# A change to a kernel

A Trainium2 kernel in Tile for eight cores. Each change is traced through the code before it is run; then its result is given, and at the end why.

## The inputs

From the reference program:

~~~python
D_MODEL = 1024
BATCH = 1
SEQ = 1024
DEPTH = 1
D_PLE = 256
HEAD_DIM = 64
ROPE_DIM = HEAD_DIM // 4
ROPE_THETA = 500000.0
N_HEADS_A = 8
N_HEADS_B = 8
WIDTH_A = N_HEADS_A * HEAD_DIM
WIDTH_B = N_HEADS_B * HEAD_DIM
N_IDX_HEADS = 8
IDX_DIM = 64
TOPK_MAX = 256
Q_BLOCK = 128
EPS = 1e-6
NEG = -1e30
SPLITS = (WIDTH_A, HEAD_DIM, HEAD_DIM, WIDTH_A,
          N_IDX_HEADS * IDX_DIM, IDX_DIM, N_IDX_HEADS,
          WIDTH_B, WIDTH_B, WIDTH_B, N_HEADS_B, WIDTH_B)
D_IN = sum(SPLITS)
kernel_name = "hybrid_dsa_fox_gated_block"
_drawn_inputs = setup_float32
def setup_float32(seed: int = 0) -> dict:
    key = jax.random.key(0)
    ks = jax.random.split(key, 14)
    f32 = jnp.float32
    nrm = lambda k, shape, fan_in: jax.random.normal(k, shape, f32) * (fan_in ** -0.5)
    x = jax.random.normal(ks[0], (BATCH, SEQ, D_MODEL), f32)
    p = jax.random.normal(ks[1], (DEPTH, BATCH, SEQ, D_PLE), f32)
    w_in = nrm(ks[2], (DEPTH, D_MODEL, D_IN), D_MODEL)
    b_forget = jax.random.uniform(ks[3], (DEPTH, N_HEADS_B), f32, 1.0, 5.0)
    w_branch_a = nrm(ks[4], (DEPTH, WIDTH_A, D_MODEL), WIDTH_A)
    w_branch_b = nrm(ks[5], (DEPTH, WIDTH_B, D_MODEL), WIDTH_B)
    w_merge = nrm(ks[6], (DEPTH, D_MODEL, 2 * D_MODEL), D_MODEL)
    w_out = nrm(ks[7], (DEPTH, D_MODEL, D_MODEL), D_MODEL)
    g_pre = 1.0 + 0.02 * jax.random.normal(ks[8], (DEPTH, D_MODEL), f32)
    g_post = 1.0 + 0.02 * jax.random.normal(ks[9], (DEPTH, D_MODEL), f32)
    w_ple = nrm(ks[10], (DEPTH, D_PLE, D_MODEL), D_PLE)
    w_ple_gate = nrm(ks[11], (DEPTH, D_MODEL, D_MODEL), D_MODEL)
    g_ple = 1.0 + 0.02 * jax.random.normal(ks[12], (DEPTH, D_MODEL), f32)
    return {"x": x, "p": p, "w_in": w_in, "b_forget": b_forget,
            "w_branch_a": w_branch_a, "w_branch_b": w_branch_b, "w_merge": w_merge,
            "w_out": w_out, "g_pre": g_pre, "g_post": g_post, "w_ple": w_ple,
            "w_ple_gate": w_ple_gate, "g_ple": g_ple}
def setup_float32(seed=0):
    import zlib
    import numpy as np
    out = dict(_drawn_inputs(seed))
    spreads = {}
    factors = {'g_post': 14.755, 'g_ple': 20.0}
    for name, (base, spread) in spreads.items():
        noise = np.random.default_rng([zlib.crc32(name.encode()), seed]).standard_normal(out[name].shape)
        drawn = base * np.exp(spread * noise) if base else spread * noise
        out[name] = __import__('jax').numpy.asarray(drawn.astype(out[name].dtype))
    for name, factor in factors.items():
        out[name] = (out[name] * factor).astype(out[name].dtype)
    return out
def setup_inputs():
    return {k: jnp.asarray(v).astype(jnp.bfloat16) for k, v in setup_float32(0).items()}
~~~

## The kernel

This version passes the check below. Parts that the changes do not touch are left out, as marked.

~~~python
import numpy as np
import ml_dtypes
import concourse.bass as bass
from concourse import mybir
from concourse.dve_ops import TENSOR_TENSOR_REDUCE_ADD_MAX
BF = mybir.dt.bfloat16
F32 = mybir.dt.float32
ALU = mybir.AluOpType
ACT = mybir.ActivationFunctionType
AX = mybir.AxisListType
G8 = [list(range(8))]
NEG = -1e30
NITER = 24
NROUND = 7
SPAN = 1.3
LIM = 400.0
TGT = 255.5
def input_shard_spec():
    m = ("core_a", "core_b", "hbm")
    return {
        "x": (None, m, None),
        "p": (None, None, m, None),
        "w_merge": (None, None, m),
    }
# ... lines 25 to 37 left out
def _consts():
# ... lines 39 to 41 left out
    tri = np.where(q[None, :] <= q[:, None], 0.0, NEG).astype(ml_dtypes.bfloat16)
# ... lines 43 to 53 left out
    sc = np.sqrt(np.pi - 1.0) / 512
# ... lines 55 to 71 left out
    c["steptab"] = st
    c["upper"] = (q[:, None] <= q[None, :]).astype(np.float32)
    d = np.zeros((8, 8), np.float32)
    d[np.arange(8), np.arange(8)] = 1.0
    c["delta"] = d
    return c
def kernel(tc, ins, outs):
    nc = tc.nc
    out = outs[0]
    C = {k: nc.inline_tensor(v, name="cst_" + k) for k, v in _consts().items()}
    pid = nc.sync.partition_id()
    w_in = ins["w_in"][0].rearrange("(t k) c -> k t c", k=128)
    PE, DVE = mybir.EngineType.PE, mybir.EngineType.DVE
    with tc.sbuf_pool(name="sb", bufs=1) as sb, tc.psum_pool(name="ps", bufs=2) as ps:
        T = lambda shape, dt, name, **kw: sb.tile(shape, dt, name=name, **kw)
        def mm_tile(name):
            return ps.tile([128, 1024], F32, name=name, tag="mm", bufs=2)
        def sm_tile(name):
            return ps.tile([128, 512], F32, name=name, tag="sm", bufs=2)
        def tp_tile(name):
            return ps.tile([128, 1024], BF, name=name, tag="tp", bufs=2)
        xt = T([128, 1024], BF, "xt")
        nc.sync.dma_start(xt[:], ins["x"][0])
        gpre = T([128, 1024], BF, "gpre")
        nc.scalar.dma_start(gpre[:], ins["g_pre"][0].partition_broadcast(128))
        ident = T([128, 128], BF, "ident")
        nc.scalar.dma_start(ident[:], C["ident"][:, :])
        wown = T([128, 8, 1232], BF, "wown", tag="wown")
        widx = wown[:, :, 640:1232]
        wqkv = wown[:, :, 0:640]
        nc.sync.dma_start(widx[:, :, 512:584], w_in[:, :, 1664:1736])
        nc.sync.dma_start(widx[:, :, 584:592], w_in[:, :, 3272:3280])
        for a in range(2):
            nc.sync.dma_start(widx[:, 4 * a:4 * a + 4, 0:512], w_in[:, 4 * a:4 * a + 4, 1152:1664])
        nc.sync.dma_start(wqkv[:, :, 512:640], w_in[:, :, 512:640])
        rope = T([128, 16], F32, "rope")
        nc.sync.dma_start(rope[:], C["rope"][bass.ds(pid * 128, 128), :])
        nc.sync.dma_start(wqkv[:, :, 0:512], w_in[:, :, 0:512])
        cmask = T([128, 1024], BF, "cmask")
        nc.sync.dma_start(cmask[:], C["cmask"][:, bass.ds(896 - pid * 128, 1024)])
        rowtab = T([128, 16], F32, "rowtab")
        nc.sync.dma_start(rowtab[:], C["rowtab"][bass.ds(pid * 128, 128), :])
        steptab = T([128, 32], F32, "steptab")
        nc.sync.dma_start(steptab[:], C["steptab"][:, :])
        wqk = T([128, 8, 128], BF, "wqk")
        nc.sync.dma_start(wqk[:, :, 0:64], w_in[:, :, bass.ds(pid * 64 + 1736, 64)])
        nc.sync.dma_start(wqk[:, :, 64:128], w_in[:, :, bass.ds(pid * 64 + 2248, 64)])
        wrow = T([128, 8, 448], BF, "wrow", tag="wrow")
        nc.sync.dma_start(wrow[:, :, 0:256], ins["w_merge"][0].rearrange("(t k) c -> k t c", k=128))
        nc.sync.dma_start(wrow[:, :, 256:320], w_in[:, :, bass.ds(pid * 64 + 640, 64)])
        nc.sync.dma_start(wrow[:, :, 320:384], w_in[:, :, bass.ds(pid * 64 + 3280, 64)])
        nc.sync.dma_start(wrow[:, :, 384:448], w_in[:, :, bass.ds(pid * 64 + 2760, 64)])
        bfg = T([128, 8], BF, "bfg")
        nc.scalar.dma_start(bfg[:], ins["b_forget"][0].partition_broadcast(128))
        upper = T([128, 128], F32, "upper")
        nc.sync.dma_start(upper[:], C["upper"][:, :])
        tri = T([128, 128], BF, "tri")
        nc.sync.dma_start(tri[:], C["tri"][:, :])
        triT = T([128, 128], BF, "triT")
        nc.sync.dma_start(triT[:], C["triT"][:, :])
        delta = T([8, 8], F32, "delta")
        nc.sync.dma_start(delta[:], C["delta"][:, :])
        ones_f = T([128, 128], F32, "ones_f")
        nc.gpsimd.memset(ones_f[:], 1.0)
        ones_b = T([128, 1], BF, "ones_b")
        nc.gpsimd.memset(ones_b[:], 1.0)
        mhalf = T([128, 1], F32, "mhalf")
        nc.gpsimd.memset(mhalf[:], -0.5)
        phalf = T([128, 1], F32, "phalf")
        nc.gpsimd.memset(phalf[:], 0.5)
        junka = T([128, 1024], BF, "junka")
        junkv = T([128, 1024], BF, "junkv")
        def rstd_of(ssq, scale, name):
            ms = T([128, 1], F32, name + "_ms")
            nc.vector.tensor_scalar(ms[:], ssq[:], scale, 1e-6, ALU.mult, ALU.add)
            r = T([128, 1], F32, name + "_r")
            nc.gpsimd.tensor_tensor(r[:], ms[:], mhalf[:], ALU.pow)
            return r
        def transpose_rows(dst, src, n, name, eng):
            t = tp_tile(name)
            for k in range(n):
                nc.tensor.transpose(t[:, k * 128:(k + 1) * 128], src[:, k * 128:(k + 1) * 128], ident[:])
            if eng == "a":
                nc.scalar.copy(dst, t[:, 0:n * 128].rearrange("p (a b) -> p a b", b=128))
            else:
                nc.vector.tensor_copy(dst, t[:, 0:n * 128].rearrange("p (a b) -> p a b", b=128))
        def alltoall(dst, src, stream, pat="R p S f -> S p R f"):
            with tc.collective(replica_groups=G8, shared_outs=[dst], sems=1, stream=stream) as cc:
                (recv,) = cc.sems
                inc = cc.remote_dma_broadcast_einops(dst, src, remote_sem=recv, rearrange=pat)
                cc.wait_inc(recv, inc, acquire=[dst])
        def allgather(dst, src, stream, pat="R p f -> S p R f"):
            with tc.collective(replica_groups=G8, shared_outs=[dst], sems=1, stream=stream) as cc:
                (recv,) = cc.sems
                inc = cc.remote_dma_broadcast_einops(dst, src, remote_sem=recv, repeat=pat)
                cc.wait_inc(recv, inc, acquire=[dst])
        ssq = T([128, 1], F32, "ssq")
        nc.scalar.activation(junka[:], xt[:], ACT.Square, accum_out=ssq[:])
        rpre = rstd_of(ssq, 1.0 / 1024, "pre")
        y = T([128, 1024], F32, "y", tag="fA")
        nc.vector.scalar_tensor_tensor(y[:], xt[:], rpre[:], gpre[:], ALU.mult, ALU.mult)
        hi = T([128, 1024], BF, "hi", tag="s_hi")
        nc.scalar.copy(hi[:], y[:])
        lo = T([128, 1024], BF, "lo", tag="s_lo")
        nc.vector.tensor_sub(lo[:], y[:], hi[:])
        hT = T([128, 8, 128], BF, "hT", tag="s_hT")
        lT = T([128, 8, 128], BF, "lT", tag="s_lT")
        transpose_rows(hT[:], hi, 8, "tph", "v")
        transpose_rows(lT[:], lo, 8, "tpl", "a")
        hall = T([128, 8, 8, 128], BF, "hall", tag="hall")
        k1 = T([128, 8, 256], BF, "k1", tag="k1")
        k2f = T([128, 8, 106], F32, "k2f")
        k2 = k2f[:].bitcast(BF)
        def rope_apply(qf, nh, name):
            cosb = rope[:, 0:8].unsqueeze(1).broadcast_to([128, nh, 8])
            sinb = rope[:, 8:16].unsqueeze(1).broadcast_to([128, nh, 8])
            t = T([128, 4, nh, 8], F32, name)
            x1, x2 = qf[:, :, 0:8], qf[:, :, 8:16]
            nc.vector.tensor_tensor(t[:, 0], x1, cosb, ALU.mult)
            nc.vector.tensor_tensor(t[:, 1], x2, sinb, ALU.mult)
            nc.vector.tensor_tensor(t[:, 2], x2, cosb, ALU.mult)
            nc.vector.tensor_tensor(t[:, 3], x1, sinb, ALU.mult)
            nc.vector.tensor_tensor(x1, t[:, 0], t[:, 1], ALU.subtract)
            nc.vector.tensor_tensor(x2, t[:, 2], t[:, 3], ALU.add)
        with tc.collective(replica_groups=G8, shared_outs=[hall[:], k1[:], k2f[:]], sems=3, stream="h") as cc:
            sh, s1, s2 = cc.sems
            pki = sm_tile("pki")
            for k in range(8):
                nc.tensor.matmul(pki[:, 0:80], hT[:, k], widx[:, k, 512:592], start=(k == 0), stop=False)
            for k in range(8):
                nc.tensor.matmul(pki[:, 0:80], lT[:, k], widx[:, k, 512:592], start=False, stop=(k == 7))
            kif = T([128, 1, 64], F32, "kif")
            nc.vector.tensor_copy(kif[:, 0], pki[:, 0:64])
            wi = T([128, 8], F32, "wi")
            nc.vector.tensor_scalar(wi[:], pki[:, 64:72], float(512 ** -0.5), None, ALU.mult)
            rope_apply(kif, 1, "ropek")
            kdup = T([128, 3, 2, 64], BF, "kdup")
            nc.vector.tensor_copy(kdup[:, 0], kif[:].broadcast_to([128, 2, 64]))
            nc.vector.tensor_sub(kdup[:, 1], kif[:].broadcast_to([128, 2, 64]), kdup[:, 0])
            tk = tp_tile("tk")
            for k in range(2):
                nc.tensor.transpose(tk[:, k * 128:(k + 1) * 128], kdup[:, k].rearrange("p a b -> p (a b)"), ident[:])
            kp1 = T([128, 256], BF, "kp1")
            nc.vector.tensor_copy(kp1[:], tk[:, 0:256])
            i1 = cc.remote_dma_broadcast_einops(k1[:], kp1[:], remote_sem=s1, repeat="R p f -> S p R f")
            ih = cc.remote_dma_broadcast_einops(hall[:].rearrange("p r t f -> p r (t f)"), hT[:].rearrange("p t f -> p (t f)"), remote_sem=sh, repeat="R p f -> S p R f")
            pq = mm_tile("pq")
            for k in range(8):
                nc.tensor.matmul(pq[:, 0:512], hT[:, k], widx[:, k, 0:512], start=(k == 0), stop=False)
            for k in range(8):
                nc.tensor.matmul(pq[:, 0:512], lT[:, k], widx[:, k, 0:512], start=False, stop=(k == 7))
            qif = T([128, 8, 64], F32, "qif", tag="qif")
            nc.scalar.copy(qif[:].rearrange("p a b -> p (a b)"), pq[:, 0:512])
            rope_apply(qif, 8, "ropei")
            qis = T([128, 8, 2, 64], BF, "qis", tag="qis")
            nc.scalar.copy(qis[:, :, 0], qif[:])
            nc.vector.tensor_sub(qis[:, :, 1], qif[:], qis[:, :, 0])
            qiT = T([128, 8, 128], BF, "qiT")
            transpose_rows(qiT[:], qis[:].rearrange("p a b c -> p (a b c)"), 8, "tqi", "a")
            cc.wait_inc(sh, ih, acquire=[hall[:]])
            cc.wait_inc(s1, i1, acquire=[k1[:]])
            pk = mm_tile("pk")
            for k in range(8):
                nc.tensor.matmul(pk[:, 512:640], hT[:, k], wqkv[:, k, 512:640], start=(k == 0), stop=(k == 7))
            for k in range(8):
                nc.tensor.matmul(pk[:, 0:512], hT[:, k], wqkv[:, k, 0:512], start=(k == 0), stop=(k == 7))
            qaf = T([128, 9, 64], F32, "qaf")
            nc.scalar.copy(qaf[:].rearrange("p a b -> p (a b)"), pk[:, 0:576])
            kp2f = T([128, 106], F32, "kp2f")
            kp2 = kp2f[:].bitcast(BF)
            fbz = T([128, 8], F32, "fbz")
            nc.vector.tensor_tensor(fbz[:], pki[:, 72:80], bfg[:], ALU.add)
            az = T([128, 8], F32, "az")
            nc.scalar.activation(az[:], fbz[:], ACT.Abs)
            nc.scalar.activation(az[:], az[:], ACT.Exp, scale=-1.0)
            nc.scalar.activation(az[:], az[:], ACT.Ln, bias=1.0)
            nc.vector.scalar_tensor_tensor(kp2f[:, 98:106], fbz[:], 0.0, az[:], ALU.min, ALU.subtract)
            nc.gpsimd.memset(kp2[64:128, 0:128], 1.0)
            nc.gpsimd.memset(kp2[:, 192:196], 1.0)
            nc.vector.tensor_copy(kp2[:, 128:192], pk[:, 576:640])
            rope_apply(qaf, 9, "ropea")
            sqa = T([128, 9, 64], BF, "sqa")
            nc.scalar.activation(sqa[:], qaf[:], ACT.Square)
            na = T([128, 9], F32, "na")
            nc.vector.tensor_reduce(na[:], sqa[:], AX.X, ALU.add)
            nc.vector.tensor_reduce(kp2[:, 193:194], na[:], AX.X, ALU.max)
            nc.vector.tensor_copy(kdup[:, 2], qaf[:, 8].unsqueeze(1).broadcast_to([128, 2, 64]))
            tk2 = tp_tile("tk2")
            nc.tensor.transpose(tk2[:, 0:128], kdup[:, 2].rearrange("p a b -> p (a b)"), ident[:])
            nc.vector.tensor_copy(kp2[0:64, 0:128], tk2[0:64, 0:128])
            i2 = cc.remote_dma_broadcast_einops(k2f[:], kp2f[:], remote_sem=s2, repeat="R p f -> S p R f")
            cc.wait_inc(s2, i2, acquire=[k2f[:]])
        def late(shape, name, src):
            t = T(shape, BF, name)
            idx = (slice(0, 1),) + (0,) * (len(shape) - 2) + (slice(0, 1),)
            nc.gpsimd.tensor_copy(t[idx], k2[0:1, 0, 192:193])
            nc.sync.dma_start(t[:], src)
            return t
        wbb = late([128, 4, 1024], "wbb", ins["w_branch_b"][0].rearrange("(t k) c -> k t c", k=128))
        wba = late([128, 4, 1024], "wba", ins["w_branch_a"][0].rearrange("(t k) c -> k t c", k=128))
        pt = late([128, 256], "pt", ins["p"][0, 0])
        wple = late([128, 2, 1024], "wple", ins["w_ple"][0].rearrange("(t k) c -> k t c", k=128))
        wout = late([128, 8, 1024], "wout", ins["w_out"][0].rearrange("(t k) c -> k t c", k=128))
        gpost = late([128, 1024], "gpost", ins["g_post"][0].partition_broadcast(128))
        gple = late([128, 1024], "gple", ins["g_ple"][0].partition_broadcast(128))
        wgate = late([128, 8, 1024], "wgate", ins["w_ple_gate"][0].rearrange("(t k) c -> k t c", k=128))
        sc = T([128, 1024], F32, "sc", tag="fA")
        racc = T([128, 8], F32, "racc")
        rj = T([128, 8], F32, "rj")
        for j in range(2):
            for h in range(8):
                pi = ps.tile([128, 512], F32, name="pi", tag="sm", bufs=2)
                nc.tensor.matmul(pi[:], qiT[:, h], k1[:, 4 * j:4 * j + 4, 0:128], start=True, stop=False)
                nc.tensor.matmul(pi[:], qiT[:, h], k1[:, 4 * j:4 * j + 4, 128:256], start=False, stop=True)
                rl = T([128, 512], F32, "rl", bufs=3)
                if j == 0:
                    nc.scalar.activation(rl[:], pi[:], ACT.Relu, accum_out=racc[:, h:h + 1])
                else:
                    nc.scalar.activation(rl[:], pi[:], ACT.Relu)
                dst = sc[:, j * 512:(j + 1) * 512]
                prev = cmask[:, j * 512:(j + 1) * 512] if h == 0 else dst
                nc.vector.scalar_tensor_tensor(dst, rl[:], wi[:, h:h + 1], prev, ALU.mult, ALU.add)
            if j == 0:
                am = T([128, 8], F32, "am")
                mu = T([128, 1], F32, "mu")
                nc.vector.tensor_tensor_reduce(am[:], racc[:], wi[:], 1.0, 0.0, ALU.mult, ALU.add, accum_out=mu[:])
                vq = T([128, 1], F32, "vq")
                nc.vector.tensor_tensor_reduce(rj[:], am[:], am[:], 1.0, 0.0, ALU.mult, ALU.add, accum_out=vq[:])
                sdr = T([128, 1], F32, "sdr")
                nc.gpsimd.tensor_tensor(sdr[:], vq[:], phalf[:], ALU.pow)
                lo0 = T([128, 1], F32, "lo0")
                nc.vector.scalar_tensor_tensor(lo0[:], mu[:], rowtab[:, 0:1], rowtab[:, 2:3], ALU.mult, ALU.add)
                nc.vector.scalar_tensor_tensor(lo0[:], sdr[:], rowtab[:, 1:2], lo0[:], ALU.mult, ALU.add)
                w0 = T([128, 1], F32, "w0")
                nc.vector.tensor_scalar(w0[:], sdr[:], rowtab[:, 3:4], None, ALU.mult)
                nlo0 = T([128, 1], F32, "nlo0")
                nc.vector.tensor_scalar(nlo0[:], lo0[:], -1.0, None, ALU.mult)
                wtab = T([128, 24], F32, "wtab")
                nc.vector.tensor_scalar(wtab[:], steptab[:, 0:24], w0[:], None, ALU.mult)
                tt = T([128, NROUND + 1, 2], F32, "tt")
                nc.vector.tensor_scalar(tt[:, 0], wtab[:, 8:10], lo0[:], None, ALU.add)
        dd = T([128, 1024], F32, "dd", tag="fB")
        for i in range(NROUND):
            cs = T([128, 2], F32, "cs", bufs=2)
            nc.vector.tensor_scalar(junkv[:], sc[:], tt[:, i, 0:1], -256.0, ALU.is_lt, ALU.add, accum_out=cs[:, 0:1])
            nc.scalar.activation(junka[:], sc[:], ACT.Sign, scale=-1.0, bias=tt[:, i, 1:2], accum_out=cs[:, 1:2])
            if i in (1, 2):
                hh = slice((i - 1) * 512, i * 512)
                nc.scalar.activation(dd[:, hh], sc[:, hh], ACT.Identity, bias=nlo0[:])
            hs = T([128, 1], F32, "hs", bufs=2)
            gj = T([128, 2], F32, "gj", bufs=2)
            nc.vector.tensor_scalar(gj[:], cs[:], 512.25, 0.0, ALU.is_le, ALU.add, accum_out=hs[:])
            wb = wtab[:, i:i + 1].broadcast_to([128, 2])
            base = T([128, 2], F32, "base", bufs=2)
            if i < NROUND - 1:
                nc.gpsimd.tensor_tensor(base[:], tt[:, i, 0:1].broadcast_to([128, 2]), wtab[:, 10 + 2 * i:12 + 2 * i], ALU.add)
                nc.vector.scalar_tensor_tensor(tt[:, i + 1], wb, hs[:], base[:], ALU.mult, ALU.add)
            else:
                nc.vector.scalar_tensor_tensor(tt[:, i + 1], wb, hs[:], tt[:, i, 0:1].broadcast_to([128, 2]), ALU.mult, ALU.add)
        tm_ = tt[:, NROUND, 0:1]
# ... lines 332 to 348 left out
        qaT = T([72, 8, 128], BF, "qaT")
        nc.gpsimd.memset(qaT[64:72], 0.0)
        tqa = tp_tile("tqa")
        for h in range(8):
            nc.tensor.transpose(tqa[0:64, h * 128:(h + 1) * 128], qab[:, h], ident[:])
        nc.scalar.copy(qaT[0:64], tqa[0:64].rearrange("p (a b) -> p a b", b=128))
        lfa = k2f[:, :, 98:106]
        lx = T([128, 8, 8], F32, "lx")
        nc.gpsimd.memset(lx[:, 0], 0.0)
        for r in range(1, 8):
            nc.gpsimd.tensor_tensor(lx[:, r], lx[:, r - 1], lfa[:, r - 1], ALU.add)
        pc = ps.tile([128, 512], F32, name="pc", tag="tp", bufs=2)
        nc.tensor.matmul(pc[:, 0:64].rearrange("p (a b) -> p a b", b=8), upper[:], lfa, start=True, stop=False)
        nc.tensor.matmul(pc[:, 0:64], ones_f[:], lx[:].rearrange("p a b -> p (a b)"), start=False, stop=True)
        csel = T([128, 8, 8], F32, "csel")
        nc.vector.tensor_tensor(csel[:], pc[:, 0:64].rearrange("p (a b) -> p a b", b=8), rowtab[:, 8:16].unsqueeze(1).broadcast_to([128, 8, 8]), ALU.mult)
        kaug = T([128, 8, 7], BF, "kaug")
        qaug = T([128, 8, 7], BF, "qaug")
        nc.gpsimd.memset(kaug[:], 1.0)
        nc.gpsimd.memset(qaug[:, :, 0:3], 1.0)
        nc.gpsimd.memset(qaug[:, :, 6:7], 0.0)
        cpos = T([128, 8], F32, "cpos")
        nc.vector.tensor_reduce(cpos[:], csel[:], AX.X, ALU.add)
        for i in range(3):
            nc.vector.tensor_copy(qaug[:, :, 3 + i], cpos[:])
            nc.vector.tensor_scalar(kaug[:, :, i], qaug[:, :, 3 + i], -1.0, None, ALU.mult)
            if i < 2:
                nc.vector.tensor_sub(cpos[:], cpos[:], qaug[:, :, 3 + i])
        def aug_to(dst, src, name):
            t = tp_tile(name)
            for r in range(8):
                nc.tensor.transpose(t[0:7, r * 128:(r + 1) * 128], src[:, r], ident[:])
            nc.vector.tensor_copy(dst[64:71], t[0:7])
        qT = T([71, 1024], BF, "qT")
        kT = T([71, 1024], BF, "kT")
        aug_to(kT, kaug, "tka")
        aug_to(qT, qaug, "tqa2")
        pn = ps.tile([128, 512], F32, name="pn", tag="tp", bufs=2)
        for j in range(2):
            pj = sm_tile("pj")
            for k in range(8):
                nc.tensor.matmul(pj[:], wqk[:, k], hall[:, 4 * j:4 * j + 4, k], start=(k == 0), stop=(k == 7))
            nc.scalar.mul(qT[0:64, j * 512:(j + 1) * 512], pj[0:64], 0.125)
            nc.vector.tensor_copy(kT[0:64, j * 512:(j + 1) * 512], pj[64:128])
            sq = T([128, 512], BF, "sq", bufs=2)
            nc.scalar.activation(sq[:], pj[:], ACT.Square)
            for r in range(4):
                nc.tensor.matmul(pn[:, 4 * j + r:4 * j + r + 1], sq[:, r * 128:(r + 1) * 128], ones_b[:], start=True, stop=True)
        send1 = T([128, 8, 320], BF, "send1")
        sgb = T([128, 8, 64], BF, "sgb")
        vaug = T([128, 8, 65], BF, "vaug")
        nc.gpsimd.memset(vaug[:, :, 64:65], 1.0)
        for r in range(0, 8, 2):
            pr = ps.tile([128, 2, 512], F32, name="pr", tag="mm", bufs=2)
            for q in range(2):
                for k in range(8):
                    nc.tensor.matmul(pr[:, q, 0:448], hall[:, r + q, k], wrow[:, k], start=(k == 0), stop=(k == 7))
            th = T([128, 2, 128], F32, "th", bufs=2)
            rr = slice(r, r + 2)
            nc.scalar.activation(send1[:, rr, 0:256], pr[:, :, 0:256], ACT.Tanh, scale=0.5)
            nc.scalar.activation(th[:], pr[:, :, 256:384], ACT.Tanh, scale=0.5)
            nc.vector.scalar_tensor_tensor(send1[:, rr, 256:320], th[:, :, 0:64], 1.0, pr[:, :, 256:320], ALU.add, ALU.mult)
            nc.vector.scalar_tensor_tensor(sgb[:, rr], th[:, :, 64:128], 1.0, pr[:, :, 320:384], ALU.add, ALU.mult)
            nc.vector.tensor_copy(vaug[:, rr, 0:64], pr[:, :, 384:448])
        recv1 = T([128, 8, 320], BF, "recv1")
        alltoall(recv1[:], send1[:], "m")
        ca = T([128, 8], F32, "ca")
        tA = T([128, 1], F32, "tA")
        nc.vector.tensor_scalar(ca[:], k2[:, :, 193], LIM, 0.0, ALU.is_gt, ALU.add, accum_out=tA[:])
        cf = T([128, 8], F32, "cf")
        tF = T([128, 1], F32, "tF")
        nc.vector.tensor_scalar(cf[:], pn[:, 0:8], LIM, 0.0, ALU.is_gt, ALU.add, accum_out=tF[:])
        nc.vector.tensor_add(tA[:], tA[:], tF[:])
        pf = sm_tile("pf")
        nc.tensor.matmul(pf[0:1, 0:1], ones_f[:, 0:1], tA[:], start=True, stop=False)
        nc.tensor.matmul(pf[0:1, 0:1], ones_f[:, 0:1], badt[:], start=False, stop=True)
        flag = T([1, 1], mybir.dt.int32, "flag")
        nc.vector.tensor_copy(flag[:], pf[0:1, 0:1])
        vflag = nc.values_load(flag[0:1, 0:1], engines=[PE, DVE], min_val=0, max_val=1 << 16)
        with tc.If(vflag > 0):
            rmax = T([128, 1], F32, "rmax")
            rmin = T([128, 1], F32, "rmin")
            nc.vector.tensor_reduce(rmax[:], sc[:], AX.X, ALU.max)
            nc.vector.scalar_tensor_tensor(md[:], cmask[:], -2.0, sc[:], ALU.mult, ALU.add)
            nc.vector.tensor_reduce(rmin[:], md[:], AX.X, ALU.min)
            rng = T([128, 1], F32, "rng")
            nc.vector.tensor_sub(rng[:], rmax[:], rmin[:])
            steps = T([128, NITER + 1], F32, "steps")
            for i in range(NITER + 1):
                nc.vector.tensor_scalar(steps[:, i:i + 1], rng[:], 1.01 / 2 ** (i + 1), None, ALU.mult)
            tb = T([128, 1], F32, "tb")
            nc.vector.scalar_tensor_tensor(tb[:], rng[:], -0.005, rmin[:], ALU.mult, ALU.add)
# ... lines 441 to 443 left out
            for i in range(NITER):
                nc.vector.tensor_scalar(junkv[:], sc[:], tb[:], 0.0, ALU.is_ge, ALU.add, accum_out=cnt[:])
                nc.vector.tensor_scalar(gs[:], cnt[:], 255.5, steps[:, i:i + 1], ALU.is_ge, ALU.mult)
                nxt = i + 1 if i < NITER - 1 else i
                nc.vector.scalar_tensor_tensor(tb[:], gs[:], tb[:], steps[:, nxt:nxt + 1], ALU.add, ALU.subtract)
            nc.vector.tensor_scalar(maskb[:], sc[:], tb[:], NEG, ALU.is_lt, ALU.mult)
            ma = T([128, 8], F32, "ma")
            for h in range(8):
# ... lines 452 to 495 left out
        oa = mm_tile("oa")
        id4 = ident[:].unsqueeze(1).broadcast_to([128, 4, 128])
        for b in range(8):
            pTa = T([128, 1024], BF, "pTa", bufs=3)
            for j in range(2):
                pl = sm_tile("pa")
                nc.tensor.matmul(pl[:], k2[0:72, b, 0:128], qaT[:, 4 * j:4 * j + 4], start=True, stop=False)
                nc.tensor.matmul(pl[:], maskb[:, b * 128:(b + 1) * 128], id4, start=False, stop=True)
                nc.scalar.activation(pTa[:, j * 512:(j + 1) * 512], pl[:], ACT.Exp)
            for h in range(8):
                bank = (h // 4) * 512 + (h % 4) * 65
                nc.tensor.matmul(oa[:, bank:bank + 65], pTa[:, h * 128:(h + 1) * 128], k2[:, b, 128:193], start=(b == 0 and h % 4 == 0), stop=(b == 7), skip_group_check=True)
        oav = oa[:].rearrange("p (a c) -> p a c", a=2)[:, :, 0:260].rearrange("p a (h d) -> p a h d", d=65)
        rda = T([128, 2, 4, 1], F32, "rda")
        nc.vector.reciprocal(rda[:], oav[:, :, :, 64:65])
        ga = T([128, 512], BF, "ga")
        for a in range(2):
            gt = T([128, 4, 64], F32, "gt", bufs=2)
            nc.vector.tensor_tensor(gt[:], oav[:, a, :, 0:64], rda[:, a].broadcast_to([128, 4, 64]), ALU.mult)
            nc.vector.tensor_tensor(ga[:, a * 256:(a + 1) * 256].rearrange("p (h d) -> p h d", d=64), gt[:], recv1[:, a * 4:a * 4 + 4, 256:320], ALU.mult)
        pT2 = T([128, 2, 128], BF, "pT2")
        transpose_rows(pT2[:], pt, 2, "tpp", "v")
        ee = T([128, 1024], F32, "ee", tag="wrow")
        ag = T([128, 1024], F32, "ag")
        for j in range(2):
            ple = sm_tile("ple")
            for k in range(2):
                nc.tensor.matmul(ple[:], pT2[:, k], wple[:, k, j * 512:(j + 1) * 512], start=(k == 0), stop=(k == 1))
            nc.vector.tensor_copy(ee[:, j * 512:(j + 1) * 512], ple[:])
        xT = T([128, 8, 128], BF, "xT", tag="qis")
        transpose_rows(xT[:], xt, 8, "txt", "v")
        for j in range(2):
            pag = sm_tile("pag")
            for k in range(8):
                nc.tensor.matmul(pag[:], xT[:, k], wgate[:, k, j * 512:(j + 1) * 512], start=(k == 0), stop=(k == 7))
            nc.vector.tensor_copy(ag[:, j * 512:(j + 1) * 512], pag[:])
        gbT = T([128, 4, 128], BF, "gbT")
# ... lines 533 to 546 left out
        ua = T([128, 4, 256], F32, "ua", tag="fC")
        u = T([128, 1024], BF, "u", tag="s_hi")
        uT = T([128, 8, 128], BF, "uT", tag="s_hT")
        pyv = pya[:].rearrange("p (c f) -> p c f", f=256)
        H = [slice(0, 512), slice(512, 1024)]
        def half_T(dst, src, j, name, eng):
            t = tp_tile(name)
            for k in range(4):
                nc.tensor.transpose(t[:, k * 128:(k + 1) * 128], src[:, j * 512 + k * 128:j * 512 + (k + 1) * 128], ident[:])
            v = t[:, 0:512].rearrange("p (a b) -> p a b", b=128)
            if eng == "a":
                nc.scalar.copy(dst[:, 4 * j:4 * j + 4], v)
            else:
                nc.vector.tensor_copy(dst[:, 4 * j:4 * j + 4], v)
        for j in range(2):
# ... lines 562 to 579 left out
        for kh in range(2):
            for j in range(2):
                for k in range(4 * kh, 4 * kh + 4):
                    nc.tensor.matmul(pg[:, H[j]], tbT[:, k], wgate[:, k, H[j]], start=(k == 0), stop=(k == 7))
        def rstd2(ssq, scale, eps, name):
            ms = T([128, 1], F32, name + "_ms")
            nc.vector.tensor_add(ms[:], ssq[:, 0:1], ssq[:, 1:2])
            nc.vector.tensor_scalar(ms[:], ms[:], scale, eps, ALU.mult, ALU.add)
            r = T([128, 1], F32, name + "_r")
            nc.gpsimd.tensor_tensor(r[:], ms[:], mhalf[:], ALU.pow)
            return r
# ... lines 591 to 612 left out
~~~

## The check

Each version is built for the chip and then run in the instruction-level simulator with its race detector on. The run must end, and the outputs must be finite and agree with the reference within bounds. A version can fail by a data race, a semaphore race, a deadlock, NaN or inf, wrong values, a read of memory that it has not written, or a refusal by the build. The simulator fills memory that was never written with NaN and refuses most reads of bytes that still belong to an earlier tile. Tile gives a tile its slot at its first write; tiles of one tag take their slots in the order in which the code first writes them, while other ready work may be reordered; a deadlock over slots is found when the kernel is built. The race detector takes semaphore waits and drains, with what follows from them, as order. Queue order serves between TensorE's matmuls and transposes, except in the row-tile case below; on another engine it does not order a compute instruction's write after an earlier compute instruction's read, whatever the distance. It also counts as data races, when nothing orders them, two engines on one PSUM bank and 32-partition quadrant, reads included; two matmuls from different row tiles of one tiling mode into one bank and quadrant; and two Pool instructions in which different Q7 cores both read or both write the same 16 partitions, the cores being counted from each operand's start partition. A wait on an engine's compute instruction covers its earlier compute instructions. Most reads of SBUF or PSUM bytes last written under another tensor's name are refused, padding included.

## Change 1, to the kernel above

~~~diff
--- before.py
+++ after.py
@@ -92,45 +92,38 @@
             return ps.tile([128, 1024], BF, name=name, tag="tp", bufs=2)
         xt = T([128, 1024], BF, "xt")
         nc.sync.dma_start(xt[:], ins["x"][0])
-        gpre = T([128, 1024], BF, "gpre")
-        nc.scalar.dma_start(gpre[:], ins["g_pre"][0].partition_broadcast(128))
         ident = T([128, 128], BF, "ident")
         nc.scalar.dma_start(ident[:], C["ident"][:, :])
+        gp8 = T([8, 128], BF, "gp8")
+        nc.scalar.dma_start(gp8[:], ins["g_pre"][0].rearrange("(t k) -> t k", k=128))
         wown = T([128, 8, 1232], BF, "wown", tag="wown")
         widx = wown[:, :, 640:1232]
         wqkv = wown[:, :, 0:640]
         nc.sync.dma_start(widx[:, :, 512:584], w_in[:, :, 1664:1736])
         nc.sync.dma_start(widx[:, :, 584:592], w_in[:, :, 3272:3280])
+        rope = T([128, 16], F32, "rope")
+        nc.sync.dma_start(rope[:], C["rope"][bass.ds(pid * 128, 128), :])
         for a in range(2):
             nc.sync.dma_start(widx[:, 4 * a:4 * a + 4, 0:512], w_in[:, 4 * a:4 * a + 4, 1152:1664])
-        nc.sync.dma_start(wqkv[:, :, 512:640], w_in[:, :, 512:640])
-        rope = T([128, 16], F32, "rope")
-        nc.sync.dma_start(rope[:], C["rope"][bass.ds(pid * 128, 128), :])
-        nc.sync.dma_start(wqkv[:, :, 0:512], w_in[:, :, 0:512])
+        bfg = T([128, 8], BF, "bfg")
+        nc.scalar.dma_start(bfg[:], ins["b_forget"][0].partition_broadcast(128))
         cmask = T([128, 1024], BF, "cmask")
         nc.sync.dma_start(cmask[:], C["cmask"][:, bass.ds(896 - pid * 128, 1024)])
         rowtab = T([128, 16], F32, "rowtab")
         nc.sync.dma_start(rowtab[:], C["rowtab"][bass.ds(pid * 128, 128), :])
+        nc.sync.dma_start(wqkv[:, :, 512:640], w_in[:, :, 512:640])
+        nc.sync.dma_start(wqkv[:, :, 0:512], w_in[:, :, 0:512])
         steptab = T([128, 32], F32, "steptab")
         nc.sync.dma_start(steptab[:], C["steptab"][:, :])
         wqk = T([128, 8, 128], BF, "wqk")
         nc.sync.dma_start(wqk[:, :, 0:64], w_in[:, :, bass.ds(pid * 64 + 1736, 64)])
         nc.sync.dma_start(wqk[:, :, 64:128], w_in[:, :, bass.ds(pid * 64 + 2248, 64)])
-        wrow = T([128, 8, 448], BF, "wrow", tag="wrow")
-        nc.sync.dma_start(wrow[:, :, 0:256], ins["w_merge"][0].rearrange("(t k) c -> k t c", k=128))
-        nc.sync.dma_start(wrow[:, :, 256:320], w_in[:, :, bass.ds(pid * 64 + 640, 64)])
-        nc.sync.dma_start(wrow[:, :, 320:384], w_in[:, :, bass.ds(pid * 64 + 3280, 64)])
-        nc.sync.dma_start(wrow[:, :, 384:448], w_in[:, :, bass.ds(pid * 64 + 2760, 64)])
-        bfg = T([128, 8], BF, "bfg")
-        nc.scalar.dma_start(bfg[:], ins["b_forget"][0].partition_broadcast(128))
         upper = T([128, 128], F32, "upper")
         nc.sync.dma_start(upper[:], C["upper"][:, :])
+        wrow = T([128, 8, 448], BF, "wrow", tag="wrow")
+        delta = T([8, 8], F32, "delta")
         tri = T([128, 128], BF, "tri")
-        nc.sync.dma_start(tri[:], C["tri"][:, :])
         triT = T([128, 128], BF, "triT")
-        nc.sync.dma_start(triT[:], C["triT"][:, :])
-        delta = T([8, 8], F32, "delta")
-        nc.sync.dma_start(delta[:], C["delta"][:, :])
         ones_f = T([128, 128], F32, "ones_f")
         nc.gpsimd.memset(ones_f[:], 1.0)
         ones_b = T([128, 1], BF, "ones_b")
@@ -165,19 +158,35 @@
                 (recv,) = cc.sems
                 inc = cc.remote_dma_broadcast_einops(dst, src, remote_sem=recv, repeat=pat)
                 cc.wait_inc(recv, inc, acquire=[dst])
+        identf = T([128, 128], F32, "identf")
+        nc.gpsimd.tensor_copy(identf[:], ident[:])
+        tg8 = tp_tile("tg8")
+        nc.tensor.transpose(tg8[:, 0:8], gp8[:], ident[0:8, 0:8])
+        gcol = T([128, 8], F32, "gcol")
+        nc.vector.tensor_copy(gcol[:], tg8[:, 0:8])
+        tpx = tp_tile("tpx")
+        for k in range(8):
+            nc.tensor.transpose(tpx[:, k * 128:(k + 1) * 128], xt[:, k * 128:(k + 1) * 128], ident[:])
+        tpx3 = tpx[:].rearrange("p (a b) -> p a b", b=128)
         ssq = T([128, 1], F32, "ssq")
         nc.scalar.activation(junka[:], xt[:], ACT.Square, accum_out=ssq[:])
-        rpre = rstd_of(ssq, 1.0 / 1024, "pre")
-        y = T([128, 1024], F32, "y", tag="fA")
-        nc.vector.scalar_tensor_tensor(y[:], xt[:], rpre[:], gpre[:], ALU.mult, ALU.mult)
-        hi = T([128, 1024], BF, "hi", tag="s_hi")
-        nc.scalar.copy(hi[:], y[:])
-        lo = T([128, 1024], BF, "lo", tag="s_lo")
-        nc.vector.tensor_sub(lo[:], y[:], hi[:])
+        y = T([128, 8, 128], F32, "y", tag="fA")
         hT = T([128, 8, 128], BF, "hT", tag="s_hT")
         lT = T([128, 8, 128], BF, "lT", tag="s_lT")
-        transpose_rows(hT[:], hi, 8, "tph", "v")
-        transpose_rows(lT[:], lo, 8, "tpl", "a")
+        for j in range(2):
+            c = slice(4 * j, 4 * j + 4)
+            nc.vector.tensor_tensor(y[:, c], tpx3[:, c], gcol[:, c].unsqueeze(2).broadcast_to([128, 4, 128]), ALU.mult)
+            nc.scalar.copy(hT[:, c], y[:, c])
+            nc.vector.tensor_sub(lT[:, c], y[:, c], hT[:, c])
+        rpre = rstd_of(ssq, 1.0 / 1024, "pre")
+        rdiag = T([128, 128], F32, "rdiag")
+        nc.vector.tensor_scalar(rdiag[:], identf[:], rpre[:], None, ALU.mult)
+        prb = sm_tile("prb")
+        nc.tensor.matmul(prb[:, 0:128], ones_f[:], rdiag[:], start=True, stop=True)
+        hN = T([128, 8, 128], BF, "hN", tag="s_hi")
+        nc.vector.tensor_tensor(hN[:], y[:], prb[:, 0:128].unsqueeze(1).broadcast_to([128, 8, 128]), ALU.mult)
+        xT = T([128, 8, 128], BF, "xT", tag="xT")
+        nc.scalar.copy(xT[:], tpx3[:])
         hall = T([128, 8, 8, 128], BF, "hall", tag="hall")
         k1 = T([128, 8, 256], BF, "k1", tag="k1")
         k2f = T([128, 8, 106], F32, "k2f")
@@ -201,9 +210,9 @@
             for k in range(8):
                 nc.tensor.matmul(pki[:, 0:80], lT[:, k], widx[:, k, 512:592], start=False, stop=(k == 7))
             kif = T([128, 1, 64], F32, "kif")
-            nc.vector.tensor_copy(kif[:, 0], pki[:, 0:64])
+            nc.vector.tensor_scalar(kif[:, 0], pki[:, 0:64], rpre[:], None, ALU.mult)
             wi = T([128, 8], F32, "wi")
-            nc.vector.tensor_scalar(wi[:], pki[:, 64:72], float(512 ** -0.5), None, ALU.mult)
+            nc.vector.tensor_scalar(wi[:], pki[:, 64:72], rpre[:], float(512 ** -0.5), ALU.mult, ALU.mult)
             rope_apply(kif, 1, "ropek")
             kdup = T([128, 3, 2, 64], BF, "kdup")
             nc.vector.tensor_copy(kdup[:, 0], kif[:].broadcast_to([128, 2, 64]))
@@ -214,14 +223,14 @@
             kp1 = T([128, 256], BF, "kp1")
             nc.vector.tensor_copy(kp1[:], tk[:, 0:256])
             i1 = cc.remote_dma_broadcast_einops(k1[:], kp1[:], remote_sem=s1, repeat="R p f -> S p R f")
-            ih = cc.remote_dma_broadcast_einops(hall[:].rearrange("p r t f -> p r (t f)"), hT[:].rearrange("p t f -> p (t f)"), remote_sem=sh, repeat="R p f -> S p R f")
+            ih = cc.remote_dma_broadcast_einops(hall[:].rearrange("p r t f -> p r (t f)"), hN[:].rearrange("p t f -> p (t f)"), remote_sem=sh, repeat="R p f -> S p R f")
             pq = mm_tile("pq")
             for k in range(8):
                 nc.tensor.matmul(pq[:, 0:512], hT[:, k], widx[:, k, 0:512], start=(k == 0), stop=False)
             for k in range(8):
                 nc.tensor.matmul(pq[:, 0:512], lT[:, k], widx[:, k, 0:512], start=False, stop=(k == 7))
             qif = T([128, 8, 64], F32, "qif", tag="qif")
-            nc.scalar.copy(qif[:].rearrange("p a b -> p (a b)"), pq[:, 0:512])
+            nc.scalar.mul(qif[:].rearrange("p a b -> p (a b)"), pq[:, 0:512], rpre[:])
             rope_apply(qif, 8, "ropei")
             qis = T([128, 8, 2, 64], BF, "qis", tag="qis")
             nc.scalar.copy(qis[:, :, 0], qif[:])
@@ -236,11 +245,11 @@
             for k in range(8):
                 nc.tensor.matmul(pk[:, 0:512], hT[:, k], wqkv[:, k, 0:512], start=(k == 0), stop=(k == 7))
             qaf = T([128, 9, 64], F32, "qaf")
-            nc.scalar.copy(qaf[:].rearrange("p a b -> p (a b)"), pk[:, 0:576])
+            nc.scalar.mul(qaf[:].rearrange("p a b -> p (a b)"), pk[:, 0:576], rpre[:])
             kp2f = T([128, 106], F32, "kp2f")
             kp2 = kp2f[:].bitcast(BF)
             fbz = T([128, 8], F32, "fbz")
-            nc.vector.tensor_tensor(fbz[:], pki[:, 72:80], bfg[:], ALU.add)
+            nc.vector.scalar_tensor_tensor(fbz[:], pki[:, 72:80], rpre[:], bfg[:], ALU.mult, ALU.add)
             az = T([128, 8], F32, "az")
             nc.scalar.activation(az[:], fbz[:], ACT.Abs)
             nc.scalar.activation(az[:], az[:], ACT.Exp, scale=-1.0)
@@ -248,7 +257,7 @@
             nc.vector.scalar_tensor_tensor(kp2f[:, 98:106], fbz[:], 0.0, az[:], ALU.min, ALU.subtract)
             nc.gpsimd.memset(kp2[64:128, 0:128], 1.0)
             nc.gpsimd.memset(kp2[:, 192:196], 1.0)
-            nc.vector.tensor_copy(kp2[:, 128:192], pk[:, 576:640])
+            nc.vector.tensor_scalar(kp2[:, 128:192], pk[:, 576:640], rpre[:], None, ALU.mult)
             rope_apply(qaf, 9, "ropea")
             sqa = T([128, 9, 64], BF, "sqa")
             nc.scalar.activation(sqa[:], qaf[:], ACT.Square)
@@ -261,6 +270,14 @@
             nc.vector.tensor_copy(kp2[0:64, 0:128], tk2[0:64, 0:128])
             i2 = cc.remote_dma_broadcast_einops(k2f[:], kp2f[:], remote_sem=s2, repeat="R p f -> S p R f")
             cc.wait_inc(s2, i2, acquire=[k2f[:]])
+        nc.gpsimd.tensor_copy(wrow[0:1, 0, 0:1], k1[0:1, 0, 0:1])
+        nc.sync.dma_start(wrow[:, :, 0:256], ins["w_merge"][0].rearrange("(t k) c -> k t c", k=128))
+        nc.sync.dma_start(wrow[:, :, 256:320], w_in[:, :, bass.ds(pid * 64 + 640, 64)])
+        nc.sync.dma_start(wrow[:, :, 320:384], w_in[:, :, bass.ds(pid * 64 + 3280, 64)])
+        nc.sync.dma_start(wrow[:, :, 384:448], w_in[:, :, bass.ds(pid * 64 + 2760, 64)])
+        nc.sync.dma_start(tri[:], C["tri"][:, :])
+        nc.sync.dma_start(triT[:], C["triT"][:, :])
+        nc.sync.dma_start(delta[:], C["delta"][:, :])
         def late(shape, name, src):
             t = T(shape, BF, name)
             idx = (slice(0, 1),) + (0,) * (len(shape) - 2) + (slice(0, 1),)
@@ -278,20 +295,20 @@
         sc = T([128, 1024], F32, "sc", tag="fA")
         racc = T([128, 8], F32, "racc")
         rj = T([128, 8], F32, "rj")
-        for j in range(2):
-            for h in range(8):
-                pi = ps.tile([128, 512], F32, name="pi", tag="sm", bufs=2)
-                nc.tensor.matmul(pi[:], qiT[:, h], k1[:, 4 * j:4 * j + 4, 0:128], start=True, stop=False)
-                nc.tensor.matmul(pi[:], qiT[:, h], k1[:, 4 * j:4 * j + 4, 128:256], start=False, stop=True)
-                rl = T([128, 512], F32, "rl", bufs=3)
-                if j == 0:
-                    nc.scalar.activation(rl[:], pi[:], ACT.Relu, accum_out=racc[:, h:h + 1])
-                else:
-                    nc.scalar.activation(rl[:], pi[:], ACT.Relu)
-                dst = sc[:, j * 512:(j + 1) * 512]
-                prev = cmask[:, j * 512:(j + 1) * 512] if h == 0 else dst
-                nc.vector.scalar_tensor_tensor(dst, rl[:], wi[:, h:h + 1], prev, ALU.mult, ALU.add)
+        order = [(0, 0), (0, 1), (1, 0), (0, 2), (0, 3), (1, 1), (0, 4), (0, 5), (1, 2), (0, 6), (0, 7), (1, 3), (1, 4), (1, 5), (1, 6), (1, 7)]
+        for j, h in order:
+            pi = ps.tile([128, 512], F32, name="pi", tag="sm", bufs=2)
+            nc.tensor.matmul(pi[:], qiT[:, h], k1[:, 4 * j:4 * j + 4, 0:128], start=True, stop=False)
+            nc.tensor.matmul(pi[:], qiT[:, h], k1[:, 4 * j:4 * j + 4, 128:256], start=False, stop=True)
+            rl = T([128, 512], F32, "rl", bufs=3)
             if j == 0:
+                nc.scalar.activation(rl[:], pi[:], ACT.Relu, accum_out=racc[:, h:h + 1])
+            else:
+                nc.scalar.activation(rl[:], pi[:], ACT.Relu)
+            dst = sc[:, j * 512:(j + 1) * 512]
+            prev = cmask[:, j * 512:(j + 1) * 512] if h == 0 else dst
+            nc.vector.scalar_tensor_tensor(dst, rl[:], wi[:, h:h + 1], prev, ALU.mult, ALU.add)
+            if j == 0 and h == 7:
                 am = T([128, 8], F32, "am")
                 mu = T([128, 1], F32, "mu")
                 nc.vector.tensor_tensor_reduce(am[:], racc[:], wi[:], 1.0, 0.0, ALU.mult, ALU.add, accum_out=mu[:])
@@ -379,21 +396,22 @@
             for r in range(8):
                 nc.tensor.transpose(t[0:7, r * 128:(r + 1) * 128], src[:, r], ident[:])
             nc.vector.tensor_copy(dst[64:71], t[0:7])
-        qT = T([71, 1024], BF, "qT")
+        qT = T([128, 1024], BF, "qT")
         kT = T([71, 1024], BF, "kT")
         aug_to(kT, kaug, "tka")
-        aug_to(qT, qaug, "tqa2")
         pn = ps.tile([128, 512], F32, name="pn", tag="tp", bufs=2)
         for j in range(2):
             pj = sm_tile("pj")
             for k in range(8):
                 nc.tensor.matmul(pj[:], wqk[:, k], hall[:, 4 * j:4 * j + 4, k], start=(k == 0), stop=(k == 7))
-            nc.scalar.mul(qT[0:64, j * 512:(j + 1) * 512], pj[0:64], 0.125)
-            nc.vector.tensor_copy(kT[0:64, j * 512:(j + 1) * 512], pj[64:128])
+            hj = slice(j * 512, (j + 1) * 512)
+            nc.scalar.mul(qT[:, hj], pj[:], 0.125 ** 0.5)
+            nc.gpsimd.tensor_copy(kT[0:64, hj], qT[64:128, hj])
             sq = T([128, 512], BF, "sq", bufs=2)
-            nc.scalar.activation(sq[:], pj[:], ACT.Square)
+            nc.gpsimd.tensor_tensor(sq[:], qT[:, hj], qT[:, hj], ALU.mult)
             for r in range(4):
                 nc.tensor.matmul(pn[:, 4 * j + r:4 * j + r + 1], sq[:, r * 128:(r + 1) * 128], ones_b[:], start=True, stop=True)
+        aug_to(qT, qaug, "tqa2")
         send1 = T([128, 8, 320], BF, "send1")
         sgb = T([128, 8, 64], BF, "sgb")
         vaug = T([128, 8, 65], BF, "vaug")
@@ -417,7 +435,7 @@
         nc.vector.tensor_scalar(ca[:], k2[:, :, 193], LIM, 0.0, ALU.is_gt, ALU.add, accum_out=tA[:])
         cf = T([128, 8], F32, "cf")
         tF = T([128, 1], F32, "tF")
-        nc.vector.tensor_scalar(cf[:], pn[:, 0:8], LIM, 0.0, ALU.is_gt, ALU.add, accum_out=tF[:])
+        nc.vector.tensor_scalar(cf[:], pn[:, 0:8], LIM * 0.125, 0.0, ALU.is_gt, ALU.add, accum_out=tF[:])
         nc.vector.tensor_add(tA[:], tA[:], tF[:])
         pf = sm_tile("pf")
         nc.tensor.matmul(pf[0:1, 0:1], ones_f[:, 0:1], tA[:], start=True, stop=False)
@@ -522,8 +540,6 @@
             for k in range(2):
                 nc.tensor.matmul(ple[:], pT2[:, k], wple[:, k, j * 512:(j + 1) * 512], start=(k == 0), stop=(k == 1))
             nc.vector.tensor_copy(ee[:, j * 512:(j + 1) * 512], ple[:])
-        xT = T([128, 8, 128], BF, "xT", tag="qis")
-        transpose_rows(xT[:], xt, 8, "txt", "v")
         for j in range(2):
             pag = sm_tile("pag")
             for k in range(8):
~~~

### Trace

**Step 1. Hunks in order.**
- Load hunk: `gpre` goes, `gp8` [8,128] comes. `rope`, `bfg` and the two `wqkv` loads move. The DMAs of `wrow`, `tri`, `triT`, `delta` leave, their `T()` calls stay.
- Norm hunk: new `identf`, `tg8`, `gcol`, `tpx` (tag tp), `y` now transposed (fA), `hT`/`lT` from unnormalised y, `rdiag`, `prb` (tag sm), `hN` (tag s_hi), `xT` (tag xT). `hi`, `lo` go.
- Collective hunks: `rpre` is applied on evacuation of `pki`, `pq`, `pk`. `hN` is sent to `hall`.
- Deferred loads: a Pool touch of `wrow`, then the moved DMAs.
- Indexer loop: `order` list interleaves j and h.
- Attention B hunk: `qT` becomes [128,1024], ACT evacuates all of `pj`, Pool makes `kT[0:64]` and `sq`. `aug_to(qT…)` moves behind the loop.
- `LIM * 0.125` threshold. The old `xT` transposes go.

**Step 2. Moved loads.** Does any read precede its writer? `rope`, `bfg`, `cmask`, `rowtab` are still loaded before the collective. `wrow` is first written by `nc.gpsimd.tensor_copy(wrow[0:1, 0, 0:1], k1[0:1, 0, 0:1])`, after `cc.wait_inc(s1, i1, acquire=[k1[:]])`. Its DMAs follow, and its first printed matmul read is in the `pr` loop, later still. The overlap of the touch and the first DMA is a write after write that Tile tracks. `tri`, `triT` and `delta` have readers only in left-out lines; no printed line before the moved DMAs reads them.

**Step 3. Transposed norm, shapes.** `tg8[:, 0:8]` is [8,128] transposed with an 8×8 identity: bf16 output, even run of 8, aligned. `tpx` is 1024 bf16 = 2048 bytes, one bank. `y[:, c]` takes one PSUM input and one SBUF input, which VectorE allows. The trip j=0 covers chunks 0..3 and j=1 covers 4..7, so `y`, `hT`, `lT` are full. `xT` is copied from `tpx3` on ACT while DVE also reads that bank. Does anything keep the two engines apart? Tile orders any same-bank pair of two engines within a tensor, so this closes.

**Step 4. Values of `rpre`.** `prb[p, j]` is the sum over k of 1 · identf[k,j] · rpre[k] = rpre[j], on every partition. In `hN` the free index is the token, so the multiplication is the right one. In `pki`, `pq`, `pk` the token is the partition, so the per-partition `rpre[:]` fits. Each printed consumer is scaled: `kif`, `wi` (by rpre and 512^-0.5), `qif`, `qaf`, `kp2[:, 128:192]`, `fbz` (`pki*rpre + bfg`). No value is missed.

**Step 5. PSUM slots before the collective.** Tag sm: `prb` slot 0, `pki` slot 1. `pki` lives until `fbz`; the `pi` tiles start after the collective. Tag tp: `tg8` 0, `tpx` 1, `tk` 0, `tqi` 1, `tk2` 0. `tqi` needs `tpx` released by its readers, the `xT` copy and the two multiplications into `y`, and none of them waits for `tqi`. There is no cycle.

**Step 6. SBUF tags.** `sc` and `y` share fA at 4096 bytes; `y` dies at `hN`. `hN` and `u` are both 2048 bytes in s_hi. Removed `gpre` balances `xT`, while `identf`, `rdiag`, `gp8` and `gcol` are added, so growth is about 1,300 bytes a partition.

**Step 7. Indexer order.** Trips: (0,0) and (1,0) each take `prev` from `cmask`; a middle trip (0,4) takes `dst`; the last is (1,7). All 16 pairs occur once, with h ascending inside each j. At (0,7), all eight columns of `racc` are written, so `mu` and `vq` are complete. `rl` has three slots used in order. Nothing wrong here.

**Step 8. Scale of branch B.** q and k each carry sqrt(0.125), so the product carries 0.125 as before. `sq` is 0.125·pj², matched by `LIM * 0.125`. `pn` still sums q and k rows together. The values hold.

**Step 9. Tag tp with the moved `aug_to`.** Order now: `tka`, `pn`, `tqa2`. `pn` lives until `cf`; `tqa2` takes the slot of `tka`, which its copy into `kT` frees. No printed tp tile comes between `tqa2` and `cf`. It closes.

**Step 10. Rows 64..70 of `qT`.** ACT writes k there, Pool reads it, and then DVE writes the augmentation over 64:71. A write after reads on another engine needs a semaphore, which Tile generates from the access history. The order is right. `qT[:]` now has 128 rows against 71 in `kT`; the matmul using them lies in left-out lines, so whether it slices 0:71 is not visible.

**Step 11. The two Pool instructions.** The new lines are:

`nc.gpsimd.tensor_copy(kT[0:64, hj], qT[64:128, hj])`
`nc.gpsimd.tensor_tensor(sq[:], qT[:, hj], qT[:, hj], ALU.mult)`

Both operand sets are in SBUF, so Pool may have them. Which Q7 core reads which partitions? Counted from the operand start, the copy's input starts at 64: core 0 reads 64..79, core 1 80..95, core 2 96..111, core 3 112..127. The product's input starts at 0: core 4 reads 64..79 and core 7 reads 112..127. For j=0 both read the same bytes, `qT[64:128, 0:512]`, through different cores. The check counts that as a race when nothing orders the two.

**Step 12. Is there an order between them?** Both wait for the ACT `mul` of the same half. The product writes `sq`, which the copy does not touch; the copy writes `kT`, which the product does not touch. The two share only reads, so Tile's RAW/WAR/WAW tracking creates no edge. `sq` has two buffers and two trips, so no slot wait enters either. Consecutive Pool instructions are no barrier between cores, as the Trainium skill's GPSIMD page states. In trip j=1 the same pair meets on columns 512:1024, again unordered.

**Step 13. Does the unchanged code contradict this reading?** `memset(kp2[64:128, 0:128])` and `memset(kp2[:, 192:196])` also send different cores to partitions 64..127, but on disjoint columns. They therefore do not settle the case of identical bytes. The removed form had DVE write `kT` and ACT write `sq`, so no such Pool pair existed. The suspicion stays open and is followed to the detector.

**Step 14. Rest of the hunk.** The Pool writes agree: `kT[0:64]` by cores 0..3, `sq` by cores 0..7, each core from partition 0. The late touch of `wrow` uses core 0 only. No further place was found.

**Step 15. Weighing.** Numerics, slots and moved loads hold on the printed lines. The one concrete fault is the unordered pair of Pool reads of `qT[64:128, hj]` by different cores, present on every schedule in which both run without a wait between. The remaining doubts are whether the left-out matmul accepts 128 rows of `qT`, and whether the detector's rule reaches a pair that only reads. The forecast is a data race reported at the `kT` copy and the `sq` product.

Verdict before the run: it fails with a data race (chance of passing: 30 in 100).

### Result

The version passed the check.

## Why change 1 passed

A near version was refused by the build:

~~~text
ValueError: I-621 (InstTensorCopy): ins[0], tensor 'pj_611', is in PSUM, which the Pool engine (nc.gpsimd) cannot read or write, and the compiler refuses it. Issue this instruction on nc.vector or nc.scalar, or give it a tensor in SBUF
~~~

From that version to this one:

~~~diff
--- before.py
+++ after.py
@@ -397,8 +397,7 @@
                 nc.tensor.transpose(t[0:7, r * 128:(r + 1) * 128], src[:, r], ident[:])
             nc.vector.tensor_copy(dst[64:71], t[0:7])
-        qT = T([71, 1024], BF, "qT")
+        qT = T([128, 1024], BF, "qT")
         kT = T([71, 1024], BF, "kT")
         aug_to(kT, kaug, "tka")
-        aug_to(qT, qaug, "tqa2")
         pn = ps.tile([128, 512], F32, name="pn", tag="tp", bufs=2)
         for j in range(2):
@@ -406,10 +405,12 @@
             for k in range(8):
                 nc.tensor.matmul(pj[:], wqk[:, k], hall[:, 4 * j:4 * j + 4, k], start=(k == 0), stop=(k == 7))
-            nc.scalar.mul(qT[0:64, j * 512:(j + 1) * 512], pj[0:64], 0.125)
-            nc.gpsimd.tensor_copy(kT[0:64, j * 512:(j + 1) * 512], pj[64:128])
+            hj = slice(j * 512, (j + 1) * 512)
+            nc.scalar.mul(qT[:, hj], pj[:], 0.125 ** 0.5)
+            nc.gpsimd.tensor_copy(kT[0:64, hj], qT[64:128, hj])
             sq = T([128, 512], BF, "sq", bufs=2)
-            nc.scalar.activation(sq[:], pj[:], ACT.Square)
+            nc.gpsimd.tensor_tensor(sq[:], qT[:, hj], qT[:, hj], ALU.mult)
             for r in range(4):
                 nc.tensor.matmul(pn[:, 4 * j + r:4 * j + r + 1], sq[:, r * 128:(r + 1) * 128], ones_b[:], start=True, stop=True)
+        aug_to(qT, qaug, "tqa2")
         send1 = T([128, 8, 320], BF, "send1")
         sgb = T([128, 8, 64], BF, "sgb")
@@ -427,5 +428,5 @@
             nc.vector.scalar_tensor_tensor(send1[:, rr, 256:320], th[:, :, 0:64], 1.0, pr[:, :, 256:320], ALU.add, ALU.mult)
             nc.vector.scalar_tensor_tensor(sgb[:, rr], th[:, :, 64:128], 1.0, pr[:, :, 320:384], ALU.add, ALU.mult)
-            nc.gpsimd.tensor_copy(vaug[:, rr, 0:64], pr[:, :, 384:448])
+            nc.vector.tensor_copy(vaug[:, rr, 0:64], pr[:, :, 384:448])
         recv1 = T([128, 8, 320], BF, "recv1")
         alltoall(recv1[:], send1[:], "m")
@@ -435,5 +436,5 @@
         cf = T([128, 8], F32, "cf")
         tF = T([128, 1], F32, "tF")
-        nc.vector.tensor_scalar(cf[:], pn[:, 0:8], LIM, 0.0, ALU.is_gt, ALU.add, accum_out=tF[:])
+        nc.vector.tensor_scalar(cf[:], pn[:, 0:8], LIM * 0.125, 0.0, ALU.is_gt, ALU.add, accum_out=tF[:])
         nc.vector.tensor_add(tA[:], tA[:], tF[:])
         pf = sm_tile("pf")
~~~

The change moves the k half of `pj` to Pool, and Pool cannot touch PSUM: the rule stands in the near version's message and in the Trainium skill's PSUM page. The near version wrote `nc.gpsimd.tensor_copy(kT[0:64, j * 512:(j + 1) * 512], pj[64:128])` and the build refused it, naming `pj_611`. It also had Pool read `pr[:, :, 384:448]`, a PSUM tile too, which the message does not name.

Here `nc.scalar.mul(qT[:, hj], pj[:], 0.125 ** 0.5)` first puts all 128 rows into SBUF. Pool's copy and product read only `qT`, and `vaug` is filled by DVE.

That widening creates a second danger: rows 64 to 70 of `qT` hold k inside the loop and the augmentation afterwards. `aug_to(qT, qaug, "tqa2")` now stands after both trips, so it writes those rows once Pool has read them. Left before the loop, the `mul` would overwrite them (not run).

Both Pool instructions read `qT[64:128, hj]` through different cores. The run reported no race; likely an order from Tile lies between them, but no printed line shows it.

On a chip. No chip run of this version is shown, and a pass in the simulator leaves that open.

The trace in hindsight. Steps 12 and 13 went wrong. Step 12 says Tile's tracking "creates no edge" between `nc.gpsimd.tensor_copy(kT[0:64, hj], qT[64:128, hj])` and the product; that was inferred from a list of RAW, WAR and WAW, without checking whether Pool pairs on different cores get a wait of their own.

Step 13 met the printed counter-evidence and dismissed it. `nc.gpsimd.memset(kp2[64:128, 0:128], 1.0)` and `nc.gpsimd.memset(kp2[:, 192:196], 1.0)` make different cores write partitions 64 to 127, and the check speaks of the same 16 partitions, not the same bytes. That pair also shows no data dependency, yet stands in a kernel that passes; likely the same protection covers both pairs.

The core count in step 11 is right, and so is its remark that Pool's operands lie in SBUF, the point on which the near version failed. Step 10 closes the reuse of rows 64 to 70 correctly. No second fault was claimed.

To carry over. When work moves to Pool, check that every operand has left PSUM, and when an evacuation is widened over rows another writer fills, check that writer now comes after the last read. Before forecasting a race between two Pool instructions on different cores, compare pairs of the same form in the passing code by the check's own terms.
